# Start-up order: weight and table loads on the sync queue, the entry layer norms on VectorE, and the places of their square roots on ScalarE

A Trainium2 kernel in raw Bass, reviewed for correctness before it was run.

## The reference

~~~python
import functools
import jax, jax.numpy as jnp
from jax import lax
import numpy as np
D_MODEL = 1024
BATCH = 1
SEQ = 512
DEPTH = 1
DEC_BATCH = 8
DEC_SEQ = 8
PAST_LEN = 4096
PAGE_SIZE = 128
CONV_CH = D_MODEL // 2
CONV_WIDTH = 31
N_HEADS = 8
HEAD_DIM = (D_MODEL // 2) // N_HEADS
ATT_W = N_HEADS * HEAD_DIM
N_IDX_HEADS = 8
IDX_DIM = 64
IDX_TOPK_MAX = 256
Q_BLOCK = 128
N_GROUPS = 4
EXPERTS_PER_GROUP = 8
N_EXPERTS = N_GROUPS * EXPERTS_PER_GROUP
TOP_K_IN_GROUP = 2
D_EXPERT = D_MODEL // 4
PLE_DIM = 256
LN_EPS = 1e-5
DEEPNORM_ALPHA = (2.0 * DEPTH) ** 0.25
DEEPNORM_BETA = (8.0 * DEPTH) ** -0.25
IDX_SCALE = (N_IDX_HEADS * IDX_DIM) ** -0.5
IN_SIZES = (CONV_CH, CONV_CH, ATT_W, ATT_W, ATT_W, N_IDX_HEADS * IDX_DIM, IDX_DIM, N_IDX_HEADS, D_MODEL, D_MODEL)
IN_COLS = sum(IN_SIZES)
IN_SPLITS = tuple(int(c) for c in np.cumsum(IN_SIZES)[:-1])
kernel_name = 'hybrid_conv_dsa_hmoe_deepnorm_step'
def layer_norm(x, g, b):
    xf = x.astype(jnp.float32)
    mu = jnp.mean(xf, axis=-1, keepdims=True)
    var = jnp.mean(jnp.square(xf - mu), axis=-1, keepdims=True)
    y = (xf - mu) * lax.rsqrt(var + LN_EPS) * g.astype(jnp.float32) + b.astype(jnp.float32)
    return y.astype(x.dtype)
def causal_depthwise_conv(buf, w, b):
    y = lax.conv_general_dilated(buf, w[:, None, :].astype(buf.dtype), window_strides=(1,), padding='VALID',
                                 dimension_numbers=('NWC', 'WIO', 'NWC'), feature_group_count=buf.shape[-1])
    return y + b
def indexer_scores(qi, wi, ki):
    s = jax.nn.relu(jnp.einsum('bqhd,bsd->bqhs', qi, ki).astype(jnp.float32))
    return jnp.einsum('bqhs,bqh->bqs', s, wi.astype(jnp.float32)) * IDX_SCALE
def select_keys(scores, q_pos, topk):
    key_pos = jnp.arange(scores.shape[-1])
    admissible = key_pos[None, None, :] <= q_pos[None, :, None]
    masked = jnp.where(admissible, scores, -jnp.inf)
    _, idx = lax.top_k(masked, topk)
    valid = idx <= q_pos[None, :, None]
    return idx, valid
def gather_rows(a, idx):
    return jax.vmap(lambda ab, ib: ab[ib])(a, idx)
def attend_selected(q, kg, vg, valid):
    logits = jnp.einsum('bqhd,bqkhd->bqhk', q, kg).astype(jnp.float32) * (HEAD_DIM ** -0.5)
    logits = jnp.where(valid[:, :, None, :], logits, -jnp.inf)
    p = jax.nn.softmax(logits, axis=-1).astype(vg.dtype)
    return jnp.einsum('bqhk,bqkhd->bqhd', p, vg)
def sparse_attention_prompt(q, k, v, qi, ki, wi):
    B, T = q.shape[0], q.shape[1]
    qblk = min(Q_BLOCK, T)
    nb = T // qblk
    topk = min(IDX_TOPK_MAX, T // 4)
    def blockify(a):
        return jnp.moveaxis(a.reshape((B, nb, qblk) + a.shape[2:]), 1, 0)
    def one_block(args):
        q_b, qi_b, wi_b, start = args
        q_pos = start + jnp.arange(qblk)
        idx, valid = select_keys(indexer_scores(qi_b, wi_b, ki), q_pos, topk)
        return attend_selected(q_b, gather_rows(k, idx), gather_rows(v, idx), valid)
    starts = jnp.arange(nb) * qblk
    out = lax.map(one_block, (blockify(q), blockify(qi), blockify(wi), starts))
    return jnp.moveaxis(out, 0, 1).reshape(q.shape)
def sparse_attention_sample(q, k_new, v_new, qi, ki_new, wi, cache_k, cache_v, cache_kidx, page_table, layer):
    B, T = q.shape[0], q.shape[1]
    page = cache_k.shape[2]
    past = page_table.shape[1] * page
    ki_past = cache_kidx[layer, page_table].reshape(B, past, IDX_DIM)
    ki_all = jnp.concatenate([ki_past, ki_new.astype(ki_past.dtype)], axis=1)
    q_pos = past + jnp.arange(T)
    topk = min(IDX_TOPK_MAX, (past + T) // 4)
    idx, valid = select_keys(indexer_scores(qi, wi, ki_all), q_pos, topk)
    is_past = idx < past
    pidx = jnp.minimum(idx, past - 1)
    phys = jnp.take_along_axis(page_table, (pidx // page).reshape(B, -1), axis=1).reshape(pidx.shape)
    off = pidx % page
    nidx = jnp.clip(idx - past, 0, T - 1)
    sel = is_past[..., None, None]
    kg = jnp.where(sel, cache_k[layer, phys, off], gather_rows(k_new, nidx))
    vg = jnp.where(sel, cache_v[layer, phys, off], gather_rows(v_new, nidx))
    return attend_selected(q, kg, vg, valid)
def token_mixing(h, conv_prefix, attend_fn, w_in, b_gate, conv_w, conv_b, lnc_g, lnc_b, w_conv_out, w_attn_out, w_o):
    B, T, _ = h.shape
    a_glu, b_glu, q, k, v, qi, ki, wi, g_c, g_a = jnp.split(h @ w_in, IN_SPLITS, axis=-1)
    glu = a_glu * jax.nn.sigmoid(b_glu)
    buf = jnp.concatenate([conv_prefix.astype(glu.dtype), glu], axis=1)
    c = jax.nn.silu(layer_norm(causal_depthwise_conv(buf, conv_w, conv_b), lnc_g, lnc_b))
    conv_branch = c @ w_conv_out
    q = q.reshape(B, T, N_HEADS, HEAD_DIM)
    k = k.reshape(B, T, N_HEADS, HEAD_DIM)
    v = v.reshape(B, T, N_HEADS, HEAD_DIM)
    qi = qi.reshape(B, T, N_IDX_HEADS, IDX_DIM)
    o = attend_fn(q, k, v, qi, ki, wi)
    attn_branch = o.reshape(B, T, ATT_W) @ w_attn_out
    gc = jax.nn.sigmoid(g_c + b_gate[:D_MODEL])
    ga = jax.nn.sigmoid(g_a + b_gate[D_MODEL:])
    mix = (gc * conv_branch + ga * attn_branch) @ w_o
    return mix, k, v, ki, buf[:, -(CONV_WIDTH - 1):]
def hier_moe(x, w_rg, b_rg, w_re, b_re, w_eg, w_eu, w_ed):
    N = x.shape[0]
    gl = (x @ w_rg).astype(jnp.float32) + b_rg.astype(jnp.float32)
    pg = jax.nn.softmax(gl, axis=-1)
    grp = jnp.argmax(gl, axis=-1)
    el = ((x @ w_re).astype(jnp.float32) + b_re.astype(jnp.float32)).reshape(N, N_GROUPS, EXPERTS_PER_GROUP)
    el_g = jnp.take_along_axis(el, grp[:, None, None], axis=1)[:, 0]
    top_p, top_i = lax.top_k(jax.nn.softmax(el_g, axis=-1), TOP_K_IN_GROUP)
    top_p = top_p / jnp.sum(top_p, axis=-1, keepdims=True)
    gate = jnp.take_along_axis(pg, grp[:, None], axis=1) * top_p
    eid = grp[:, None] * EXPERTS_PER_GROUP + top_i
    combine = jnp.sum(jax.nn.one_hot(eid, N_EXPERTS, dtype=jnp.float32) * gate[..., None], axis=1)
    hg = jnp.einsum('nd,edf->nef', x, w_eg)
    hu = jnp.einsum('nd,edf->nef', x, w_eu)
    hidden = jax.nn.silu(hg) * hu * combine[..., None].astype(x.dtype)
    return jnp.einsum('nef,efd->nd', hidden, w_ed)
def channel_stage(x1, p, w_rg, b_rg, w_re, b_re, w_eg, w_eu, w_ed, w_pg, w_pp, ln2_g, ln2_b):
    B, T, D = x1.shape
    ffn = hier_moe(x1.reshape(B * T, D), w_rg, b_rg, w_re, b_re, w_eg, w_eu, w_ed).reshape(B, T, D)
    ple = jax.nn.sigmoid(x1 @ w_pg) * (p @ w_pp)
    return layer_norm(DEEPNORM_ALPHA * x1 + ffn + ple, ln2_g, ln2_b)
def setup_inputs(seed: int = 0) -> dict:
    key = jax.random.key(seed)
    ks = jax.random.split(key, 40)
    f32 = jnp.float32
    def nrm(i, shape, scale):
        return jax.random.normal(ks[i], shape, f32) * scale
    n_pages = PAST_LEN // PAGE_SIZE
    n_used = DEC_BATCH * n_pages
    n_pool = n_used + max(1, n_used // 4)
    page_table = jax.random.permutation(ks[0], n_pool)[:n_used].reshape(DEC_BATCH, n_pages).astype(jnp.int32)
    L = DEPTH
    return {
        'x_prompt': nrm(1, (BATCH, SEQ, D_MODEL), 1.0),
        'x_sample': nrm(2, (DEC_BATCH, DEC_SEQ, D_MODEL), 1.0),
        'cache_k': nrm(3, (L, n_pool, PAGE_SIZE, N_HEADS, HEAD_DIM), 1.0),
        'cache_v': nrm(4, (L, n_pool, PAGE_SIZE, N_HEADS, HEAD_DIM), 1.0),
        'cache_kidx': nrm(5, (L, n_pool, PAGE_SIZE, IDX_DIM), 1.0),
        'state_conv': nrm(6, (L, DEC_BATCH, CONV_WIDTH - 1, CONV_CH), 0.5),
        'page_table': page_table,
        'p_prompt': nrm(7, (L, BATCH, SEQ, PLE_DIM), 1.0),
        'p_sample': nrm(8, (L, DEC_BATCH, DEC_SEQ, PLE_DIM), 1.0),
        'ln0_g': 1.0 + nrm(9, (D_MODEL,), 0.02),
        'ln0_b': nrm(10, (D_MODEL,), 0.02),
        'w_in': nrm(11, (L, D_MODEL, IN_COLS), D_MODEL ** -0.5),
        'b_gate': nrm(12, (L, 2 * D_MODEL), 0.1),
        'conv_w': nrm(13, (L, CONV_WIDTH, CONV_CH), CONV_WIDTH ** -0.5),
        'conv_b': nrm(14, (L, CONV_CH), 0.02),
        'lnc_g': 1.0 + nrm(15, (L, CONV_CH), 0.02),
        'lnc_b': nrm(16, (L, CONV_CH), 0.02),
        'w_conv_out': nrm(17, (L, CONV_CH, D_MODEL), CONV_CH ** -0.5),
        'w_attn_out': nrm(18, (L, ATT_W, D_MODEL), ATT_W ** -0.5),
        'w_o': nrm(19, (L, D_MODEL, D_MODEL), DEEPNORM_BETA * D_MODEL ** -0.5),
        'ln1_g': 1.0 + nrm(20, (L, D_MODEL), 0.02),
        'ln1_b': nrm(21, (L, D_MODEL), 0.02),
        'w_rg': nrm(22, (L, D_MODEL, N_GROUPS), D_MODEL ** -0.5),
        'b_rg': nrm(23, (L, N_GROUPS), 0.01),
        'w_re': nrm(24, (L, D_MODEL, N_EXPERTS), D_MODEL ** -0.5),
        'b_re': nrm(25, (L, N_EXPERTS), 0.01),
        'w_eg': nrm(26, (L, N_EXPERTS, D_MODEL, D_EXPERT), D_MODEL ** -0.5),
        'w_eu': nrm(27, (L, N_EXPERTS, D_MODEL, D_EXPERT), D_MODEL ** -0.5),
        'w_ed': nrm(28, (L, N_EXPERTS, D_EXPERT, D_MODEL), DEEPNORM_BETA * D_EXPERT ** -0.5),
        'w_pg': nrm(29, (L, D_MODEL, D_MODEL), D_MODEL ** -0.5),
        'w_pp': nrm(30, (L, PLE_DIM, D_MODEL), DEEPNORM_BETA * PLE_DIM ** -0.5),
        'ln2_g': 1.0 + nrm(31, (L, D_MODEL), 0.02),
        'ln2_b': nrm(32, (L, D_MODEL), 0.02),
    }
def reference(x_prompt, x_sample, cache_k, cache_v, cache_kidx, state_conv, page_table, p_prompt, p_sample,
              ln0_g, ln0_b, w_in, b_gate, conv_w, conv_b, lnc_g, lnc_b, w_conv_out, w_attn_out, w_o,
              ln1_g, ln1_b, w_rg, b_rg, w_re, b_re, w_eg, w_eu, w_ed, w_pg, w_pp, ln2_g, ln2_b):
    hp = layer_norm(x_prompt, ln0_g, ln0_b)
    hs = layer_norm(x_sample, ln0_g, ln0_b)
    kp_l, vp_l, kip_l, cp_l = [], [], [], []
    ks_l, vs_l, kis_l, cs_l = [], [], [], []
    for l in range(DEPTH):
        mix_w = (w_in[l], b_gate[l], conv_w[l], conv_b[l], lnc_g[l], lnc_b[l], w_conv_out[l], w_attn_out[l], w_o[l])
        ffn_w = (w_rg[l], b_rg[l], w_re[l], b_re[l], w_eg[l], w_eu[l], w_ed[l], w_pg[l], w_pp[l], ln2_g[l], ln2_b[l])
        zero_prefix = jnp.zeros((hp.shape[0], CONV_WIDTH - 1, CONV_CH), hp.dtype)
        mix_p, k_p, v_p, ki_p, c_p = token_mixing(hp, zero_prefix, sparse_attention_prompt, *mix_w)
        x1p = layer_norm(DEEPNORM_ALPHA * hp + mix_p, ln1_g[l], ln1_b[l])
        hp = channel_stage(x1p, p_prompt[l], *ffn_w)
        sample_attend = functools.partial(sparse_attention_sample, cache_k=cache_k, cache_v=cache_v,
                                          cache_kidx=cache_kidx, page_table=page_table, layer=l)
        mix_s, k_s, v_s, ki_s, c_s = token_mixing(hs, state_conv[l], sample_attend, *mix_w)
        x1s = layer_norm(DEEPNORM_ALPHA * hs + mix_s, ln1_g[l], ln1_b[l])
        hs = channel_stage(x1s, p_sample[l], *ffn_w)
        kp_l.append(k_p); vp_l.append(v_p); kip_l.append(ki_p); cp_l.append(c_p)
        ks_l.append(k_s); vs_l.append(v_s); kis_l.append(ki_s); cs_l.append(c_s)
    new_k_prompt = jnp.stack(kp_l)
    new_v_prompt = jnp.stack(vp_l)
    new_kidx_prompt = jnp.stack(kip_l)
    new_conv_prompt = jnp.stack(cp_l)
    new_k_sample = jnp.stack(ks_l)
    new_v_sample = jnp.stack(vs_l)
    new_kidx_sample = jnp.stack(kis_l)
    new_conv_sample = jnp.stack(cs_l)
    return (hp, hs, new_k_prompt, new_v_prompt, new_kidx_prompt, new_conv_prompt,
            new_k_sample, new_v_sample, new_kidx_sample, new_conv_sample)
_drawn_inputs = setup_inputs
def setup_inputs(seed=0):
    import zlib
    import numpy as np
    out = dict(_drawn_inputs(seed))
    spreads = {}
    factors = {'b_gate': 5.451,
     'conv_b': 4.188,
     'lnc_g': 7.607,
     'lnc_b': 8.0,
     'b_rg': 32.265,
     'b_re': 6.689,
     'ln2_g': 24.126,
     'ln2_b': 22.912,
     'cache_k': 3.455,
     'cache_kidx': 2.823}
    for name, (base, spread) in spreads.items():
        noise = np.random.default_rng([zlib.crc32(name.encode()), seed]).standard_normal(out[name].shape)
        drawn = base * np.exp(spread * noise) if base else spread * noise
        out[name] = __import__('jax').numpy.asarray(drawn.astype(out[name].dtype))
    for name, factor in factors.items():
        out[name] = (out[name] * factor).astype(out[name].dtype)
    return out
~~~

## The kernel before

This version passed the check below.

Parts that the change does not touch are left out, as marked.

~~~python
from contextlib import ExitStack
import numpy as np
import concourse.bass as bass
from concourse import mybir
F32 = mybir.dt.float32
I32 = mybir.dt.int32
U32 = mybir.dt.uint32
ALU = mybir.AluOpType
ACT = mybir.ActivationFunctionType
AX = mybir.AxisListType
P = 128
D = 1024
KC = D // P
NP = 512
NB, NQ = 8, 8
NS = NB * NQ
N = NP + NS
HN = N // 2
PT = NP // P
TILES = [(t * P, P) for t in range(PT)] + [(NP, NS)]
NT = len(TILES)
H, HD = 8, 64
CC = H * HD // P
CW = 31
PRE = CW - 1
PAGES, PG, NPOOL = 32, 128, 320
PAST = PAGES * PG
HALF = PAST // 2
WORK = HALF + NQ // 2
TOPS = 256
TOPP = 128
NG, EG, NE, F = 4, 8, 32, 256
FC = F // P
PLE = 256
EPS = 1e-5
GQ = 4
NGR = NS // GQ
KEYS = TOPS + NS
ALPHA = 2.0 ** 0.25
ISC = float((H * HD) ** -0.5)
ASC = float(HD ** -0.5)
NEG = -3.0e38
TAKEN = -3.3e38
CUT = -3.2e38
FAR = -1.0e30
C_A, C_B, C_Q, C_K, C_V, C_QI, C_KI, C_GC, C_GA = 0, 512, 1024, 1536, 2048, 2560, 3072, 3144, 4168
GW = 256
WSLOTS = 3
RING = 4
TR = 4
KXS = 6
KXP = 8
BLK = 64
NOVER = (2 * N - NE) // (BLK + 1)
NBLK = NE + NOVER
XR = 6
YR = 4
EARLY = (NOVER + 1) // 2
OVERS = [k // 2 if k % 2 == 0 else EARLY + k // 2 for k in range(NOVER)]
# ... lines 60 to 70 left out
BLOCKS = block_order()
POS = {b: p for p, b in enumerate(BLOCKS)}
# ... lines 73 to 106 left out
CONST, CCOL = constants()
UNITS = PT * H
PCONV = 2
GATES = [[("gcP", g, c), ("gcS", g, c)] for g in range(4) for c in range(2)]
BY_VECTOR = 8
MICRO = ("T", "KQ", "QK", "EX", "PT", "PV", "OS", "croot", "lroot")
# ... lines 113 to 151 left out
TENSOR = {"T": 1.2, "KQ": 0.0, "QK": 3.2, "EX": 0.0, "PT": 0.8, "PV": 3.1, "OS": 1.0}
SCALAR = {"ncS": 0.7, "ncP": 0.7, "gcP": 0.5, "gcS": 0.5, "gaP": 0.5, "gaS": 0.5, "cv": 0.7, "cn": 4.2, "pv": 0.3, "cbP": 0.5, "cbS": 0.5, "abP": 0.7, "oT": 0.4, "abS": 0.4, "abT": 0.4,
          "T": 1.15, "EX": 1.9, "PT": 0.5, "croot": 1.5}
VECTOR = {"cstat": 1.2, "cnorm": 0.8, "csilu": 0.8, "cbP": 0.45, "cbS": 0.45, "abP": 1.5, "abT": 0.9, "osum": 0.8, "max": 1.1, "sum": 0.2, "om": 0.8, "KQ": 2.3, "weigh": 0.5, "conv": 1.03, "bias": 0.4}
ENDING = [("abP", 0, 0), ("oT",), ("abP", 0, 1), ("abS", 0), ("abP", 1, 0), ("abT", 0), ("abP", 1, 1),
# ... lines 157 to 312 left out
ATTENTION, VJOBS = interleaved()
WO_ORDER = (0, 3, 1, 2)
def schedule():
    jobs = []
    jobs += [("vec",)]
    def turned(i, *pages):
        return [("kxT", i, p, s) for p in pages for s in range(2)]
    jobs += turned(0, 0, 1) + [("hT", PT, 0), ("hT", PT, 1)] + turned(0, 2) + [("kw", PT)] + turned(0, *range(3, KXP))
    jobs += [("qiS", 0)] + turned(1, 0) + [("kiS",), ("qiT", 0), ("wcol",)] + turned(1, 1)
    jobs += [("scn",)] + turned(1, 2) + [("scnew",)] + turned(1, *range(3, KXP))
    jobs += [("sc", i, c, b) for c in range(4) for b in range(4) for i in range(2)]
    jobs += [("hT", t, s) for t in range(PT) for s in range(2)]
    jobs += [("kiP",)] + [("kw", t) for t in range(PT)]
# ... lines 326 to 356 left out
JOBS = schedule()
RINGED = [j for j in JOBS if j[0] not in MICRO]
NUM = {j: n for n, j in enumerate(RINGED)}
TURN = {}
# ... lines 361 to 365 left out
TKINDS = ("pi", "qk", "cbP", "cbS", "abP", "abT", "wo", "woS", "pg", "pgS", "pp")
PAIRED = [("woS", 0), ("woS", 1), ("pgS", 0), ("pgS", 1)]
TNUM = {}
for _j in RINGED:
    if _j[0] in TKINDS:
        TNUM[_j] = len(TNUM)
TJOBS = list(TNUM)
LATE = {j: n for n, j in enumerate(j for j in TJOBS if j[0] in ("wo", "woS", "pg", "pgS", "pp"))}
TAKEN_AT = {}
for _j in TJOBS:
    if _j[0] != "qk":
        TAKEN_AT[_j] = len(TAKEN_AT) + 1
LN_ORDER = [PT] + list(range(PT))
WGROUPS = ([(C_KI, 72, ("kw", PT), ("kw", PT - 1)), (C_QI, GW, ("qiS", 0), ("qiP", 0, 1)), (C_QI + GW, GW, ("qiT", 0), ("qiP", 1, 1))]
           + [(at + g * GW, GW, (kind + "P", g, 0), (kind + "S", g, 1))
              for kind, at, n in (("b", C_B, 2), ("a", C_A, 2), ("k", C_K, 2), ("q", C_Q, 2), ("gc", C_GC, 4), ("ga", C_GA, 4)) for g in range(n)]
           + [(C_V + g * GW, GW, ("v", g, 0), ("vS", 0)) for g in range(2)]
           + [(g * GW, GW, ("cbP", g, 0), ("cbS", g, 1), "w_conv_out") for g in range(4)]
           + [(g * GW, 2 * GW, ("abP", g, 0), ("abP", g + 1, 1), "w_attn_out") for g in (0, 2)]
           + [(g * GW, GW, ("wo", g, 0), ("woS", WO_ORDER.index(g) // 2), "w_o") for g in range(3)]
           + [(g * GW, GW, ("pg", g, 0), ("pgS", g // 2), "w_pg") for g in range(4)]
           + [(g * GW, GW, ("pp", g, 0), ("pp", g, NT - 1), "w_pp") for g in range(4)])
WGROUPS.sort(key=lambda group: NUM[group[2]])
LAST_USE = [NUM[group[3]] for group in WGROUPS]
assert LAST_USE == sorted(LAST_USE)
GROUP_OF = {}
for _n, _g in enumerate(WGROUPS):
    _kind = _g[2][0]
    GROUP_OF[{"kw": ("ki",), "qiT": ("qi", 1)}.get(_kind, (_kind.rstrip("PS"),) + _g[2][1:2])] = _n
WKINDS = ("qiP", "kiP", "kw", "bP", "bS", "aP", "aS", "kP", "kS", "qP", "qS", "v", "gcP", "gcS", "gaP", "gaS",
          "cbP", "cbS", "abP", "abS", "wo", "pg", "pp")
def group_of(job):
    kind = job[0]
    if kind in ("kiP", "kw"):
        return GROUP_OF[("ki",)]
    if kind in ("abP", "abS"):
        return GROUP_OF[("ab", job[1] // 2 * 2 if kind == "abP" else 2 * job[1])]
    return GROUP_OF[(kind.rstrip("PS"), job[1])]
CHUNKS = [(0, 80), (80, 160), (160, 224), (224, TOPS)]
MAP_AT = {1: 21, 2: 46}
CLEN = PRE + NP + NB * (PRE + NQ) - PRE
PRODUCTS = {}
_beside = RINGED[NUM[("bP", 1, 0)]:NUM[("offs",)]]
_pace = sum(cost(_j) for _j in _beside) / (PCONV * CW + 0.5)
_n, _due = 0, 0.0
for _j in _beside:
    _due += cost(_j) / _pace
    _take = min(int(_due), PCONV * CW - _n)
    PRODUCTS[_j] = range(_n, _n + _take)
    _n += _take
    _due -= _take
assert _n == PCONV * CW
GROUP_AT = {g[2]: n for n, g in enumerate(WGROUPS)}
PG0 = GROUP_AT[("pg", 0, 0)]
ROOT_BEFORE = {("kxT", 0, 0, 0): 0, ("kxT", 0, 7, 0): 1, ("kxT", 1, 2, 0): 2, ("kxT", 1, 5, 0): 3, ("sc", 0, 0, 0): 4}
def query_loads():
    before = {n: [] for n in range(len(WGROUPS))}
    place = {j: i for i, j in enumerate(JOBS)}
    n = WSLOTS
    for k in range((NGR - BY_VECTOR) * GQ):
        g, j = divmod(k, GQ)
        at = place[("KQ", BY_VECTOR + g - 1, j)] if g else place[("QK", BY_VECTOR - 1)]
        while place[RINGED[LAST_USE[n - WSLOTS]]] < at:
            n += 1
        before[n].append(k)
    return before
QUERIES_BEFORE = query_loads()
def hold(eng, passed, signal, value):
    eng.wait_ge(signal, value)
    eng.sem_inc(passed, 1)
def program(nc, I, O, S):
    ctx = ExitStack()
    with ctx:
        KB = 256
        arena = ctx.enter_context(nc.sbuf_tensor("arena", [P, 207 * KB + 128], F32))
        top = [0]
        def view(at, shape):
            n = int(np.prod(shape))
            ap = arena[:, at:at + n]
            if len(shape) == 2:
                ap = ap.rearrange("p (a b) -> p a b", b=shape[1])
            elif len(shape) == 3:
                ap = ap.rearrange("p (a b c) -> p a b c", b=shape[1], c=shape[2])
            elif len(shape) == 4:
                ap = ap.rearrange("p (a b c d) -> p a b c d", b=shape[1], c=shape[2], d=shape[3])
            return ap
        def take(*shape):
            at = top[0]
            top[0] += (int(np.prod(shape)) + 7) // 8 * 8
            assert top[0] <= 207 * KB + 128, (shape, top[0] / KB)
            return view(at, shape)
        def sem(name):
            return ctx.enter_context(nc.semaphore(name))
        cst = take(CONST.shape[1])
        C = {k: cst[:, a:a + n] for k, (a, n) in CCOL.items()}
        ident = C["ident"]
        st = take(2, 6)
        mv = take(4)
        sm = take(16)
        mv8 = take(8)
        um = take(4, 4)
        gate = take(NT, 2)
        ht_at = top[0]
        hT = take(KC, N)
        wring = take(WSLOTS, KC, GW)
        x_at = top[0]
        mixT = take(KC, N)
# ... lines 473 to 509 left out
        ptf = take(PAGES)
        pti = take(PAGES).bitcast(I32)
        pgi = take(2).bitcast(I32)
        kxi = take(2, KXP).bitcast(I32)
# ... lines 514 to 563 left out
        eset = [ra(3 * KC * F), rb(3 * KC * F), rb(3 * KC * F)]
        w_at = x_at - WSLOTS * KC * GW
        over_up = [view(ht_at + i * 2 * KC * F, (KC, 2, F)) for i in range(2)]
        over_down = view(ht_at + 4 * KC * F, (FC, D))
        assert ht_at + KC * N == w_at and 5 * KC * F <= KC * N + WSLOTS * KC * GW
        wo3 = view(ki_at + NT * D, (KC, GW))
        def wide_slot(i):
# ... lines 571 to 578 left out
        ys = view(ys_at, (YR, 512))
        rc = region(ys_at, ys_at + 3 * D)
        xT = rk_(3, 4, P)
        sig = rk_(P)
        act_ = rk_(P)
        hid = rk_(2, P)
        hidT = rk_(2, P)
        cmp_ = rk_(NOVER, NE)
        in_block = xT.rearrange("p a b c -> p (a b c)")[:, 0:2 * NT * NBLK].rearrange("p (n b) -> p n b", b=NBLK)
        in_place = xT.rearrange("p a b c -> p (a b c)")[:, 2 * NT * NBLK:2 * NT * (NBLK + BLK)].rearrange("p (n i) -> p n i", i=BLK)
        pT = rb(PLE // P, N)
        ptok = ra(NT - 1, PLE)
        ptoks = view(x_at + 3 * KC * F, (PLE,))
        wr = rb(KC, NG + NE)
        br = rb(NG + NE)
        rl = rc(NT, NG + NE)
        r1 = rc(NT, NG + NE)
        r2 = rc(NT, NG + NE)
        rr = [rc(NT) for _ in range(12)]
        member = C["qrow"][:, 0:3 * NT * NE].rearrange("p (a t e) -> p a t e", a=3, t=NT)
        ranks = rc((NT + 1) * NE)
        blocks = rc(4, NE)
        over = rk_(NT, NE)
        table = rb(NOVER)
        turns = rb(NOVER + 2)
        again = rb(3, NOVER)
        widx = rb(2, NOVER).bitcast(I32)
        slots = rb(2, NT).bitcast(I32)
        pairid = rb(2, NT).bitcast(I32)
        plist = rb(NBLK)
        prows = rb(NBLK)
        slist = rb(NBLK).bitcast(I32)
        glist = rb(NBLK).bitcast(I32)
        beside = rb(2, GW)
        half_of = rc(2, 2, NT).bitcast(U32)
        halff = rc(2, 2 * NT)
        pidf = rc(2 * NT)
        pgk = rc(NT, GW)
        ytok = view(x_at, (NT, 2, D))
        assert x_at + NT * 2 * D <= ki_at
        spot = view(tbuf_at, (NT, 2, P))
        assert 6 * D <= 3 * KC * F + 3 * D
        def handed(job, width, rows):
            if job in LATE:
                half = LATE[job] % (2 * TR)
                return tbuf[0:rows, half // 2, half % 2 * GW:half % 2 * GW + width]
            return tbuf[0:rows, TNUM[job] % TR, 0:width]
        PS = [ctx.enter_context(nc.psum_tensor(f"ps{i}", [P, 512], F32)) for i in range(8)]
        ident_in = sem("ident_in")
        const_in = sem("const_in")
        norm_in = sem("norm_in")
        vec_in = sem("vec_in")
        x_in = [sem("x_in0"), sem("x_in1")]
        norm_step = sem("norm_step")
        h_ready = sem("h_ready")
        var_ready = sem("var_ready")
        root_ready = sem("root_ready")
        h_out = [sem("h_out0"), sem("h_out1")]
        w_in_ = [sem(f"w_in{i}") for i in range(WSLOTS)]
        full = sem("full")
        drained = sem("drained")
        pages_in = sem("pages_in")
        kx_in = [sem(f"kx_in{i}") for i in range(KXS)]
        kxi_ready = sem("kxi_ready")
        z_ready = sem("z_ready")
        w2_ready = sem("w2_ready")
        summed = sem("summed")
        st_out = sem("st_out")
        kt_out = [sem("kt_out0"), sem("kt_out1")]
        taken = sem("taken")
        glu_ready = sem("glu_ready")
        nc_out = sem("nc_out")
        lists_ready = sem("lists_ready")
        bias_ready = sem("bias_ready")
        qs_ready = sem("qs_ready")
        qz_clear = sem("qz_clear")
        qz_ready = sem("qz_ready")
        vpad_ready = sem("vpad_ready")
        max_ready = sem("max_ready")
        exp_done = sem("exp_done")
        p_ready = sem("p_ready")
        prod_ready = sem("prod_ready")
        conv_add = sem("conv_add")
        page_ready = sem("page_ready")
        hot_step = sem("hot_step")
        row_ready = sem("row_ready")
        conv_ready = sem("conv_ready")
        conv_dve = sem("conv_dve")
        cnorm_ready = sem("cnorm_ready")
        csilu_ready = sem("csilu_ready")
        idx_ready = sem("idx_ready")
        k_in = [sem(f"k_in{j}") for j in range(GQ)]
        v_in = [sem(f"v_in{j}") for j in range(GQ)]
        q_out = sem("q_out")
        qb_in = [sem(f"qb_in{j}") for j in range(GQ)]
        kq_mul = sem("kq_mul")
        kq_done = sem("kq_done")
        ps_clear = sem("ps_clear")
        k_turned = sem("k_turned")
        k_act = sem("k_act")
        lg_full = sem("lg_full")
# ... lines 680 to 705 left out
        xt_drained = sem("xt_drained")
        u_full = sem("u_full")
        s_done = sem("s_done")
        a_done = sem("a_done")
        hid_ready = sem("hid_ready")
        y_full = sem("y_full")
        ht_full = sem("ht_full")
        ht_drained = sem("ht_drained")
        y_act = sem("y_act")
        y_out = [sem(f"y_out{i}") for i in range(YR)]
        ln2_in = sem("ln2_in")
        pairs_ready = sem("pairs_ready")
        plist_full = sem("plist_full")
        yt_in = [sem(f"yt_in{i}") for i in range(NT)]
        y_ready = sem("y_ready")
        spot_ready = sem("spot_ready")
        sum_full = sem("sum_full")
        spread_ready = sem("spread_ready")
        deviation_ready = sem("deviation_ready")
        out_done = sem("out_done")
        passed = {e: sem(f"{e}_passed") for e in ("pool", "pe", "act", "dve", "sp")}
        block = ctx.enter_context(nc.Block())
        @block.sync
        def _(sp):
            sp.dma_start(pgi, I["pt_cols"]).then_inc(pages_in, 16)
            sp.dma_start(xt[0:NS, 0, :], I["x_sample"]).then_inc(x_in[0], 16)
            sp.dma_start(cst[:, 0:P], I["const"][:, 0:P]).then_inc(ident_in, 16)
            sp.dma_start(lng, I["ln0_g"].rearrange("(a d) -> a d", a=1).to_broadcast([P, D])).then_inc(norm_in, 16)
            sp.dma_start(lnb, I["ln0_b"].rearrange("(a d) -> a d", a=1).to_broadcast([P, D])).then_inc(norm_in, 16)
            def load_x(i):
                t = LN_ORDER[i]
                at, rows = TILES[t]
                src = I["x_prompt"][at:at + rows, :] if t < PT else I["x_sample"]
                sp.dma_start(xt[0:rows, i % 2, :], src).then_inc(x_in[i % 2], 16)
            def load_w(n):
                if n >= WSLOTS:
                    sp.wait_ge(full, LAST_USE[n - WSLOTS] + 1)
                at, cols = WGROUPS[n][:2]
                if len(WGROUPS[n]) == 4:
                    src = I["w_in"].rearrange("(p k) c -> p k c", k=KC)
                elif WGROUPS[n][4] == "w_pg":
                    src = I["w_pg"].rearrange("(p k) c -> p k c", k=KC)
                else:
                    src = I[WGROUPS[n][4]].rearrange("(k p) c -> p k c", p=P)
                slot = wide_slot(n % WSLOTS) if cols > GW else wring[:, n % WSLOTS, 0:src.shape[1], 0:cols]
                sp.dma_start(slot, src[:, :, at:at + cols]).then_inc(w_in_[n % WSLOTS], 16)
            def load_expert(e):
                s = e % 3
                sp.dma_start(eset[s][:, 0:2 * KC * F], I["w_gu"][e * P:(e + 1) * P, :]).then_inc(up_in[s], 16)
                sp.dma_start(eset[s][:, 2 * KC * F:], I["w_dn"][e * P:(e + 1) * P, :]).then_inc(down_in[s], 16)
            load_w(0)
            load_w(1)
            sp.dma_start(cst[:, P:], I["const"][:, P:]).then_inc(const_in, 16)
            load_w(2)
            load_x(1)
            sp.dma_start(pti, I["pt_rows"]).then_inc(const_in, 16)
            for i, t in enumerate(LN_ORDER):
                at, rows = TILES[t]
                sp.wait_ge(h_ready, i + 1)
                sp.dma_start(S["h"][at:at + rows, :], ht[0:rows, i, :]).then_inc(h_out[i % 2], 16)
                if i + 2 < NT:
                    load_x(i + 2)
            sp.dma_start(O["conv_s"][:, 0:PRE - NQ, :], I["state"].rearrange("(b r) c -> b r c", b=NB)[:, NQ:, :]).then_inc(stdone, 16)
            def load_queries(k):
                n = BY_VECTOR * GQ + k
                if k == 0:
                    sp.wait_ge(q_out, 16)
                    sp.wait_ge(lg_full, BY_VECTOR)
                if k >= GQ:
                    sp.wait_ge(kq_mul, k - GQ + 1)
                sp.dma_start(qb[:, k % GQ, :], S["q"][n:n + 1, :].to_broadcast([P, H * HD])).then_inc(qb_in[k % GQ], 16)
            for n in range(WSLOTS, len(WGROUPS)):
                for k in QUERIES_BEFORE[n]:
                    load_queries(k)
                if WGROUPS[n][2] == ("wo", 0, 0):
                    sp.wait_ge(full, after("cbS", 3, 1))
                    sp.dma_start(ptok, I["p_prompt"].rearrange("(t p) c -> p t c", p=P)).then_inc(p_in, 16)
                    sp.dma_start(ptoks[0:NS], I["p_sample"]).then_inc(p_in, 16)
                if WGROUPS[n][2] == ("wo", 1, 0):
                    sp.wait_ge(pv_done, NGR)
                    sp.dma_start(wo3, I["w_o"].rearrange("(k p) c -> p k c", p=P)[:, :, 3 * GW:]).then_inc(wo3_in, 16)
                    for i in range(2):
                        sp.wait_ge(h_out[i], 16 * (3 - i))
                    for t, (at, rows) in enumerate(TILES):
                        sp.dma_start(hres[0:rows, t, :], S["h"][at:at + rows, :]).then_inc(hres_in, 16)
                if WGROUPS[n][2] == ("pg", 0, 0):
                    sp.wait_ge(taken, TAKEN_AT[("abP", 3, 1)])
                    sp.wait_ge(st_out, 32 * NT)
                    sp.dma_start(lng1, I["ln1_g"].rearrange("(a d) -> a d", a=1).to_broadcast([P, D])).then_inc(ln_in, 16)
                    sp.dma_start(lnb1, I["ln1_b"].rearrange("(a d) -> a d", a=1).to_broadcast([P, D])).then_inc(ln_in, 16)
                    sp.dma_start(wr, I["w_r"].rearrange("(p k) c -> p k c", k=KC)).then_inc(wr_in, 16)
                    sp.dma_start(br, I["b_r"].rearrange("(a d) -> a d", a=1).to_broadcast([P, NG + NE])).then_inc(wr_in, 16)
                    sp.dma_start(pairid, I["pairid"]).then_inc(wr_in, 16)
                    for t in range(PT - 1):
                        sp.wait_ge(x1_ready, t + 1)
                        sp.dma_start(S["x1"][t * P:t * P + P, :], hres[:, t, :]).then_inc(x1_out, 16)
                    for m in range(n, n + WSLOTS):
                        load_w(m)
                    for t in range(PT - 1, NT):
                        at, rows = TILES[t]
                        sp.wait_ge(x1_ready, t + 1)
                        sp.dma_start(S["x1"][at:at + rows, :], hres[0:rows, t, :]).then_inc(x1_out, 16)
                    sp.wait_ge(full, after("woS", 1))
                    for e in range(3):
                        load_expert(e)
                    sp.dma_start(lng1, I["ln2_g"].rearrange("(a d) -> a d", a=1).to_broadcast([P, D])).then_inc(ln2_in, 16)
                    sp.dma_start(lnb1, I["ln2_b"].rearrange("(a d) -> a d", a=1).to_broadcast([P, D])).then_inc(ln2_in, 16)
                if not PG0 <= n < PG0 + WSLOTS:
                    load_w(n)
            for e in range(3, NE):
                sp.wait_ge(y_full, POS[("base", e - 3)] + 1)
# ... lines 817 to 838 left out
        def _(pl):
# ... lines 840 to 843 left out
            for i in range(2):
                for j in range(KXP):
# ... lines 846 to 849 left out
                    if m >= KXS:
                        o = m - KXS
                        pl.wait_ge(full, after("kxT", o // KXP, o % KXP, 1))
                    pl.indirect_dma_start(kx[m % KXS], None, src,
                                          bass.IndirectOffsetOnAxis(ap=kxi[:, i, j:j + 1], axis=0)
                                          ).then_inc(kx_in[m % KXS], 16)
            pl.wait_ge(full, after("sc", 1, 3, 3))
            nc.gpsimd.memset(gluP[:, :, 0:PRE], 0.0).then_inc(glu_ready, 1)
            pl.wait_ge(glu_ready, 1)
# ... lines 859 to 978 left out
        def _(pe):
# ... lines 980 to 984 left out
            def group(job):
                if job in GROUP_AT:
                    n = GROUP_AT[job]
                    pe.wait_ge(w_in_[n % WSLOTS], 16 * (n // WSLOTS + 1))
                if job[0] in WKINDS and job[:2] != ("wo", 3):
                    group.slot = group_of(job) % WSLOTS
            def weights(c0, c1):
                return wring[:, group.slot, :, c0:c1]
# ... lines 993 to 1007 left out
            def slot_of(kind, g):
                return wring[:, GROUP_OF[(kind, g)] % WSLOTS, :, 0:GW]
            pairs = []
            def head_sums(c, b):
                pe.wait_ge(drained, after("sc", 1, c, b))
                for i in range(2):
                    nb = 4 * i + b
# ... lines 1015 to 1090 left out
            for job in JOBS:
# ... lines 1092 to 1256 left out
                elif kind == "qiS":
                    pe.wait_ge(drained, after("hT", PT, 1))
                    pe.wait_ge(w_in_[GROUP_OF[("qi", 1)] % WSLOTS], 16)
                    mm = paired_rows(ps, hT, [slot_of("qi", i) for i in range(2)])
                elif kind == "qiT":
# ... lines 1262 to 1276 left out
                elif kind == "wcol":
                    pe.wait_ge(z_ready, 1)
                    mm = nc.tensor.matmul(ps[:, 0:NB], zsel[0:NS, :], C["bsel"][0:NS, :], start=True, stop=True)
                elif kind == "kxT":
                    i, p, s = a
                    m = i * KXP + p
                    if s == 0:
                        pe.wait_ge(kx_in[m % KXS], 16 * (m // KXS + 1))
                    for j in range(4):
                        o = (4 * s + j) * P
                        mm = nc.tensor.transpose(ps[:, j * P:j * P + P], kx[m % KXS][:, o:o + P], ident)
                elif kind == "sc":
                    i, c, b = a
                    if job == ("sc", 0, 0, 0):
                        pe.wait_ge(drained, after("kxT", 1, KXP - 1, 1))
                        pe.wait_ge(w2_ready, NB)
                    if i == 0:
# ... lines 1294 to 1428 left out
        def _(act):
# ... lines 1430 to 1488 left out
            for job in JOBS:
# ... lines 1490 to 1503 left out
                ps = PS[n % RING]
                if job in ROOT_BEFORE:
                    i = ROOT_BEFORE[job]
                    root(i, TILES[LN_ORDER[i]][1])
                act.wait_ge(full, n + 1)
# ... lines 1509 to 1535 left out
                elif kind == "wcol":
                    ins = nc.scalar.activation(wcol, ps[:, 0:NB], cp)
                elif kind == "kxT":
                    i, p, s = a
                    k0 = p * 8 + 4 * s
                    ins = nc.scalar.activation(kiT[i].rearrange("p b g k -> p (b g) k")[:, :, k0:k0 + 4],
                                               ps.rearrange("p (j g) -> p g j", j=4), cp)
                elif kind == "sc":
                    i, c, b = a
                    if 4 * c + b >= 2:
# ... lines 1546 to 1697 left out
                    at, rows = TILES[a[1]]
                    act.wait_ge(drained, n + 1)
                    act.dma_start(O["v_p"][at:at + rows, :], vtok[0:rows, a[1], :]).then_inc(st_out, 16)
                if kind == "vS":
                    act.wait_ge(drained, n + 1)
                    act.dma_start(O["v_s"], vtok[0:NS, PT, :]).then_inc(st_out, 16)
            def sigmoid_act(p):
                act.wait_ge(u_full, p + 1)
                if p:
                    act.wait_ge(a_done, p)
                nc.scalar.activation(sig, PS[2 + p % 2][:, 0:P], ACT.Sigmoid).then_inc(s_done, 1)
            def rows_act(p):
                act.wait_ge(y_full, p + 1)
                if p >= YR:
                    act.wait_ge(y_out[p % YR], 16 * (p // YR))
                nc.scalar.activation(ys[:, p % YR, :], PS[5 + p % 2][:, :], cp).then_inc(y_act, 1)
            act.wait_ge(glist_ready, 1)
            for p in range(NBLK):
                sigmoid_act(p)
                if p:
                    rows_act(p - 1)
            rows_act(NBLK - 1)
            for t in range(NT):
                rows = TILES[t][1]
                act.wait_ge(spread_ready, t + 1)
                nc.scalar.activation(um[0:rows, t % 4, 3:4], um[0:rows, t % 4, 2:3], ACT.Sqrt).then_inc(deviation_ready, 1)
        @block.vector
        def _(dve):
            steps = [0]
            def step(ins):
                steps[0] += 1
                ins.then_inc(norm_step, 1)
                dve.wait_ge(norm_step, steps[0])
            def entry_norm(t):
                rows = TILES[LN_ORDER[t]][1]
                x, h = xt[0:rows, t % 2, :], ht[0:rows, t, :]
                dve.wait_ge(x_in[t % 2], 16 * (t // 2 + 1))
                nc.vector.bn_stats(st[0:rows, 0, :], x[:, 0:512])
                step(nc.vector.bn_stats(st[0:rows, 1, :], x[:, 512:1024]))
                step(nc.vector.bn_aggr(mv[0:rows, 0:2], st[0:rows]))
                nc.vector.tensor_scalar(mv[0:rows, 2:3], mv[0:rows, 1:2], EPS, None, ALU.add).then_inc(var_ready, 1)
                dve.wait_ge(root_ready, t + 1)
                step(nc.vector.reciprocal(mv[0:rows, 2:3], mv[0:rows, 3:4]))
                step(nc.vector.tensor_scalar(h, x, mv[0:rows, 0:1], mv[0:rows, 2:3], ALU.subtract, ALU.mult))
                if t == 0:
                    dve.wait_ge(norm_in, 32)
                step(nc.vector.tensor_tensor(h, h, lng[0:rows], ALU.mult))
                nc.vector.tensor_tensor(h, h, lnb[0:rows], ALU.add).then_inc(h_ready, 1)
            entry_norm(0)
            dve.wait_ge(ident_in, 16)
            dve.wait_ge(const_in, 32)
            dve.wait_ge(drained, after("kw", PT))
            nc.vector.tensor_tensor(zsel[0:NS, :].rearrange("p (a h q) -> p a h q", a=2, h=H),
                                    C["qsel"][0:NS, :].rearrange("p (a h q) -> p a h q", a=2, h=H),
                                    kw[0:NS, NT - 1, 64:72].unsqueeze(1).unsqueeze(3).to_broadcast([NS, 2, H, NQ]),
                                    ALU.mult).then_inc(z_ready, 1)
            entry_norm(1)
            dve.wait_ge(drained, after("wcol"))
            for b in range(NB):
                nc.vector.tensor_scalar(w2[:, b, :], C["w2mask"][:, b * 32:(b + 1) * 32], wcol[:, b:b + 1], None,
                                        ALU.mult).then_inc(w2_ready, 1)
            entry_norm(2)
            entry_norm(3)
            entry_norm(4)
            dve.wait_ge(drained, after("scnew"))
            step(nc.vector.tensor_tensor(work[:, HALF:], scn, C["newmask"], ALU.add))
            for c in range(4):
                dve.wait_ge(summed, 4 * c + 4)
                step(nc.vector.tensor_scalar(work[:, c * 512:(c + 1) * 512], PS[4 + c][:, :], ISC, None, ALU.mult))
            L = [lst[:, i, :] for i in range(8)]
            V = nc.vector
            page, key, row = L[0], L[1], L[2]
            step(V.tensor_copy(ptf, pti))
            for r in range(TOPS // 8):
                m = vals[:, r * 8:r * 8 + 8]
                step(V.max(m, work))
                V.max_index(idxu[:, r * 8:r * 8 + 8], m, work)
                step(V.match_replace(work, m, work, TAKEN))
                for c0, c1 in CHUNKS:
                    if c1 == r * 8 + 8:
                        sub = idxu[:, c0:c1]
                        V.tensor_scalar(L[5].bitcast(U32)[:, c0:c1], sub, 63, None, ALU.bitwise_and)
                        step(V.tensor_scalar(L[4].bitcast(U32)[:, c0:c1], sub, 6, None, ALU.logical_shift_right))
                        step(V.tensor_copy(page[:, c0:c1], L[4].bitcast(U32)[:, c0:c1]))
                        n = CHUNKS.index((c0, c1))
                        if n:
                            dve.wait_ge(row_ready, n)
                        V.tensor_tensor(view(hot_at, (PAGES, c1 - c0)), page[:, c0:c1].unsqueeze(1).to_broadcast([P, PAGES, c1 - c0]),
                                        C["pagecol"].unsqueeze(2).to_broadcast([P, PAGES, c1 - c0]), ALU.is_equal).then_inc(page_ready, 1)
                        V.tensor_scalar(key[:, c0:c1], sub, 2.0, C["par"], ALU.mult, ALU.add)
                        step(V.tensor_scalar(L[6][:, c0:c1], L[5].bitcast(U32)[:, c0:c1], 2.0, C["par"], ALU.mult, ALU.add))
            v0, k0, reven = vals[0:NS], key[0:NS], row[0:NS]
            v1, k1, rodd = L[4][0:NS], L[5][0:NS], L[6][0:NS]
            V.tensor_copy(v1, vals[NS:P, ::-1])
            step(V.tensor_copy(k1, key[NS:P, ::-1]))
            c0, c1 = L[3][0:NS], L[7][0:NS]
            V.tensor_tensor(c0, v0, v1, ALU.is_equal)
            step(V.tensor_tensor(c1, k0, k1, ALU.is_lt))
            step(V.tensor_tensor(c0, c0, c1, ALU.mult))
            step(V.tensor_tensor(c1, v0, v1, ALU.is_gt))
            step(V.tensor_tensor(c0, c0, c1, ALU.add))
            dve.wait_ge(row_ready, len(CHUNKS))
            step(V.scalar_tensor_tensor(row, row, float(PG), L[6], ALU.mult, ALU.add))
            step(V.tensor_copy(rodd, row[NS:P, ::-1]))
            step(V.tensor_tensor(reven, reven, rodd, ALU.subtract))
            step(V.tensor_tensor(reven, reven, c0, ALU.mult))
            V.tensor_tensor(rodd, reven, rodd, ALU.add).then_inc(lists_ready, 1)
            step(V.tensor_tensor(k0, k0, k1, ALU.subtract))
            step(V.tensor_tensor(k0, k0, c0, ALU.mult))
            step(V.tensor_tensor(k0, k0, k1, ALU.add))
            dve.wait_ge(vpad_ready, 1)
            V.tensor_scalar(bias[0:NS, 0:TOPS], k0, float(PAST), FAR, ALU.is_ge, ALU.mult)
            step(V.tensor_tensor(newsel[0:NS], k0.unsqueeze(1).to_broadcast([NS, NQ, TOPS]),
                                 C["newkey"][0:NS].unsqueeze(2).to_broadcast([NS, NQ, TOPS]), ALU.is_equal))
            step(V.tensor_reduce(sm[0:NS, 0:NQ], newsel[0:NS], AX.X, ALU.add))
            own = bias[0:NS, TOPS:KEYS]
            step(V.tensor_tensor(own.rearrange("p (b q) -> p b q", b=NB), C["bsel"][0:NS].unsqueeze(2).to_broadcast([NS, NB, NQ]),
                                 sm[0:NS, 0:NQ].unsqueeze(1).to_broadcast([NS, NB, NQ]), ALU.mult))
            V.tensor_scalar(own, own, 1.0, -FAR, ALU.subtract, ALU.mult).then_inc(bias_ready, 1)
            def slot(job, width, rows=P):
                dve.wait_ge(drained, NUM[job] + 1)
                return handed(job, width, rows)
            dve.wait_ge(drained, after("offs"))
# ... lines 1821 to 1861 left out
            def head_score(t, h):
# ... lines 1863 to 1866 left out
                wi = kw[:, t, 64 + h:65 + h]
                sc = pbias[t]
                tb = slot(("pi", t, h), w)
                if h == 0:
                    V.tensor_scalar(sc, tb, wi, None, ALU.mult).then_inc(taken, 1)
                else:
                    V.scalar_tensor_tensor(sc, tb, wi, sc, ALU.mult, ALU.add).then_inc(taken, 1)
                dve.wait_ge(taken, TAKEN_AT[("pi", t, h)])
            def select_round(t, r):
                w = (t + 1) * P
                sc = pbias[t]
                if r == 0:
                    step(V.tensor_scalar(sc, sc, ISC, None, ALU.mult))
                    step(V.tensor_tensor(sc[:, w - P:w], sc[:, w - P:w], C["causal"], ALU.add))
                step(V.max(mv8, sc))
                step(V.match_replace(sc, mv8, sc, TAKEN))
            def unit(u):
                t = u // H
# ... lines 1885 to 1913 left out
            for job in VJOBS:
# ... lines 1915 to 1921 left out
                elif kind == "bias":
                    sc = pbias[a[0]]
                    step(V.tensor_scalar(sc, sc, CUT, FAR, ALU.is_gt, ALU.mult))
                elif kind == "unit":
                    unit(*a)
# ... lines 1927 to 2190 left out
def kernel(**inputs):
# ... lines 2192 to 2196 left out
    arrays = {
# ... lines 2198 to 2201 left out
        "pt_rows": np.tile(np.repeat(pt, NQ, 0), (2, 1)), "pt_cols": pt.reshape(2, P).T,
# ... lines 2203 to 2217 left out
    I = {k: nc.dram_tensor("in_" + k, v.shape, mybir.dt.from_np(v.dtype), kind="ExternalInput").ap() for k, v in arrays.items()}
# ... lines 2219 to 2221 left out
    O = {k: nc.dram_tensor("out_" + k, s, F32, kind="ExternalOutput").ap() for k, s in outs.items()}
    S = {"x1": nc.dram_tensor("scr_x1", [N, D], F32, kind="Internal").ap(),
         "ypair": nc.dram_tensor("scr_ypair", [2 * N, D], F32, kind="Internal").ap(),
         "h": nc.dram_tensor("scr_h", [N, D], F32, kind="Internal").ap(),
         "q": nc.dram_tensor("scr_q", [NS, H * HD], F32, kind="Internal").ap()}
# ... lines 2227 to 2235 left out
~~~

## The change

The change gets the sample tokens to the indexer's key scoring sooner. All three first weight groups are loaded ahead of the constants and the next activation tile, and the page table gets a semaphore of its own, so VectorE no longer waits for it early. VectorE forms the query weights `w2` straight after the sample tile's norm, and norms the four prompt tiles afterwards. ScalarE takes the matching square roots between the first scoring jobs instead of between the page transposes.

~~~diff
--- before.py
+++ after.py
@@ -416,9 +416,9 @@
     _due -= _take
 assert _n == PCONV * CW
 GROUP_AT = {g[2]: n for n, g in enumerate(WGROUPS)}
 PG0 = GROUP_AT[("pg", 0, 0)]
-ROOT_BEFORE = {("kxT", 0, 0, 0): 0, ("kxT", 0, 7, 0): 1, ("kxT", 1, 2, 0): 2, ("kxT", 1, 5, 0): 3, ("sc", 0, 0, 0): 4}
+ROOT_BEFORE = {("kxT", 0, 0, 0): 0, ("sc", 0, 0, 0): 1, ("sc", 0, 0, 2): 2, ("sc", 0, 1, 0): 3, ("sc", 0, 1, 2): 4}
 def query_loads():
     before = {n: [] for n in range(len(WGROUPS))}
     place = {j: i for i, j in enumerate(JOBS)}
     n = WSLOTS
@@ -625,8 +625,9 @@
             return tbuf[0:rows, TNUM[job] % TR, 0:width]
         PS = [ctx.enter_context(nc.psum_tensor(f"ps{i}", [P, 512], F32)) for i in range(8)]
         ident_in = sem("ident_in")
         const_in = sem("const_in")
+        table_in = sem("table_in")
         norm_in = sem("norm_in")
         vec_in = sem("vec_in")
         x_in = [sem("x_in0"), sem("x_in1")]
         norm_step = sem("norm_step")
@@ -752,14 +753,14 @@
             def load_expert(e):
                 s = e % 3
                 sp.dma_start(eset[s][:, 0:2 * KC * F], I["w_gu"][e * P:(e + 1) * P, :]).then_inc(up_in[s], 16)
                 sp.dma_start(eset[s][:, 2 * KC * F:], I["w_dn"][e * P:(e + 1) * P, :]).then_inc(down_in[s], 16)
-            load_w(0)
-            load_w(1)
+            for n in range(WSLOTS):
+                load_w(n)
             sp.dma_start(cst[:, P:], I["const"][:, P:]).then_inc(const_in, 16)
-            load_w(2)
+            sp.wait_ge(w_in_[WSLOTS - 1], 16)
             load_x(1)
-            sp.dma_start(pti, I["pt_rows"]).then_inc(const_in, 16)
+            sp.dma_start(pti, I["pt_rows"]).then_inc(table_in, 16)
             for i, t in enumerate(LN_ORDER):
                 at, rows = TILES[t]
                 sp.wait_ge(h_ready, i + 1)
                 sp.dma_start(S["h"][at:at + rows, :], ht[0:rows, i, :]).then_inc(h_out[i % 2], 16)
@@ -1744,30 +1745,29 @@
                 step(nc.vector.tensor_tensor(h, h, lng[0:rows], ALU.mult))
                 nc.vector.tensor_tensor(h, h, lnb[0:rows], ALU.add).then_inc(h_ready, 1)
             entry_norm(0)
             dve.wait_ge(ident_in, 16)
-            dve.wait_ge(const_in, 32)
+            dve.wait_ge(const_in, 16)
             dve.wait_ge(drained, after("kw", PT))
             nc.vector.tensor_tensor(zsel[0:NS, :].rearrange("p (a h q) -> p a h q", a=2, h=H),
                                     C["qsel"][0:NS, :].rearrange("p (a h q) -> p a h q", a=2, h=H),
                                     kw[0:NS, NT - 1, 64:72].unsqueeze(1).unsqueeze(3).to_broadcast([NS, 2, H, NQ]),
                                     ALU.mult).then_inc(z_ready, 1)
-            entry_norm(1)
             dve.wait_ge(drained, after("wcol"))
             for b in range(NB):
                 nc.vector.tensor_scalar(w2[:, b, :], C["w2mask"][:, b * 32:(b + 1) * 32], wcol[:, b:b + 1], None,
                                         ALU.mult).then_inc(w2_ready, 1)
-            entry_norm(2)
-            entry_norm(3)
-            entry_norm(4)
+            for i in range(1, NT):
+                entry_norm(i)
             dve.wait_ge(drained, after("scnew"))
             step(nc.vector.tensor_tensor(work[:, HALF:], scn, C["newmask"], ALU.add))
             for c in range(4):
                 dve.wait_ge(summed, 4 * c + 4)
                 step(nc.vector.tensor_scalar(work[:, c * 512:(c + 1) * 512], PS[4 + c][:, :], ISC, None, ALU.mult))
             L = [lst[:, i, :] for i in range(8)]
             V = nc.vector
             page, key, row = L[0], L[1], L[2]
+            dve.wait_ge(table_in, 16)
             step(V.tensor_copy(ptf, pti))
             for r in range(TOPS // 8):
                 m = vals[:, r * 8:r * 8 + 8]
                 step(V.max(m, work))
~~~

## The check

The check is the build for the chip, then a run in the instruction-level simulator with its race detector on. The run must end, and the outputs must be finite and agree with the reference within bounds. The ways it can end:

A. it passes
B. a data race: two accesses to the same memory (SBUF, PSUM or DRAM) that nothing orders, a PSUM bank conflict among them
C. a semaphore race: a wait that different increments can meet, or an increment or clear that is not ordered with a wait and can change what the wait sees
D. deadlock or hang: instructions wait on each other for ever, whether the build finds the cycle, the simulator stops, or the run times out
E. NaN or inf turns up in an output or on the way
F. wrong values: finite, but they differ from the reference by more than the check allows
G. a read of memory that was never written or still holds another tile's data, or an access out of bounds
H. the build refuses the kernel: no space, an operand or instruction that the hardware rules do not allow, or a check of the builder such as low-precision accumulation
I. the chip stops the program with an error

## The review, before the run

**Cycle between ScalarE and VectorE (the largest risk).** `entry_norm(i)` raises `var_ready`, then stops at `dve.wait_ge(root_ready, t + 1)`. ScalarE serves root i where `ROOT_BEFORE` puts it.
- Roots 1 to 4 now sit before `("sc",0,0,0)`, `("sc",0,0,2)`, `("sc",0,1,0)` and `("sc",0,1,2)`. The job list runs c, then b, then i, so these four keys exist and stand in rising order.
- TensorE's first scoring job needs `pe.wait_ge(w2_ready, NB)`. Had `w2` stayed behind `entry_norm(1)`, any job before root 1 that needs `w2` would close a cycle. The change moves the `w2` loop ahead of `for i in range(1, NT)`. `w2` then needs only `wcol` drained, and that job stands before `sc` on ScalarE.
- After `w2`, norms 1 to 4 need only `x_in` and `root_ready`. VectorE waits for no TensorE result until `scnew`, which is drained before any `sc`, so ScalarE waiting for `var_ready` cannot wait on itself.
- Banks `PS[4 + c]` are four separate banks for c = 0..3, so late VectorE reads of them do not hold the sums back.

**Sync queue.** It now blocks on `sp.wait_ge(w_in_[WSLOTS - 1], 16)`.
- `load_w(2)` is already issued and has no wait of its own, since n < `WSLOTS`. It is the only increment of that semaphore so far; the next, from group 5, comes after this wait in the same program. Sixteen is the full completion count.
- The loop over `LN_ORDER` then waits for `h_ready` 1 to 5. h_ready 5 needs root 4, at `("sc",0,1,2)`. Groups from 3 on load only after that loop, but jobs up to there use only the ki and two qi groups, all loaded. The prompt `hT` and `kiP` jobs come after every `sc`. No cycle.

**`const_in` and `table_in`.** The constants give 16 and VectorE waits for 16. The table gives 16 on `table_in`, and `dve.wait_ge(table_in, 16)` stands directly before `V.tensor_copy(ptf, pti)`, the visible read of `pti`. A leftover wait for `const_in` at 32 on another engine would hang, but no other shown line waits on it. TensorE's use of `C["bsel"]` in `wcol` follows `z_ready`, which follows the constants.

**`xt` slots.** Tile i uses slot i % 2.
- Waits on `x_in[0]` are 16, 32, 48 for i = 0, 2, 4; on `x_in[1]` they are 16, 32 for i = 1, 3.
- Each reload follows `sp.wait_ge(h_ready, i + 1)`, after the last read of that slot. Safe.

**`mv`, `st`.** ScalarE writes `mv` column 3 after `var_ready`; VectorE's previous read of it ended in a `step`. Norms 2 to 4 already ran back to back, so norms 1 and 2 adjoining adds no new hazard.

**`ht`.** There is one slot per norm, `ht[0:rows, t, :]`, so nothing is reused.

**Weakened implied orders.** `w2_ready` no longer implies norm 1, and the `kxT` drains no longer imply roots 1 to 3. That would matter only for memory shared with `xt`. Before the change, norm 4 was still running as `("sc",0,0,0)` began, so `xt` slot 0 already had to survive into scoring. Slot 1 could be exposed only if the `sc` output lay exactly on it, which nothing suggests. By `("sc",1,3,3)`, where GpSimd clears `gluP`, root 4 is implied through the ring of `drained`, as before.

**Resources and numerics.** One more semaphore leaves roughly 140 to 150 in use, of the 256 on the core, of which some are reserved. Shapes and arithmetic are unchanged.

**Least trust.** The memory map left out around `xt`, for the twelve `sc` jobs that now run before root 4.

Chances: A 91%, B 3%, C 1%, D 3%, E 0.3%, F 0.7%, G 0.5%, H 0.4%, I 0.1%.
Forecast: A.

## The result

The version passed the check. It also gave the right result on a Trainium2 chip.

## An earlier try

An earlier version of this change failed with a semaphore race:

~~~text
SemaphoreRace: DVE (I-9367) waits for semaphore $101 const_in >= 16, which can be met by SP (I-60) (incremented it to 16) and also by SP (I-63) (incremented it to 32): on hardware the wait may pass after either.
~~~

From that version to this one:

~~~diff
--- before.py
+++ after.py
@@ -620,18 +620,19 @@
         assert 6 * D <= 3 * KC * F + 3 * D
         def handed(job, width, rows):
             if job in LATE:
                 half = LATE[job] % (2 * TR)
                 return tbuf[0:rows, half // 2, half % 2 * GW:half % 2 * GW + width]
             return tbuf[0:rows, TNUM[job] % TR, 0:width]
         PS = [ctx.enter_context(nc.psum_tensor(f"ps{i}", [P, 512], F32)) for i in range(8)]
         ident_in = sem("ident_in")
         const_in = sem("const_in")
+        table_in = sem("table_in")
         norm_in = sem("norm_in")
         vec_in = sem("vec_in")
         x_in = [sem("x_in0"), sem("x_in1")]
         norm_step = sem("norm_step")
         h_ready = sem("h_ready")
         var_ready = sem("var_ready")
         root_ready = sem("root_ready")
         h_out = [sem("h_out0"), sem("h_out1")]
         w_in_ = [sem(f"w_in{i}") for i in range(WSLOTS)]
@@ -752,19 +753,19 @@
             def load_expert(e):
                 s = e % 3
                 sp.dma_start(eset[s][:, 0:2 * KC * F], I["w_gu"][e * P:(e + 1) * P, :]).then_inc(up_in[s], 16)
                 sp.dma_start(eset[s][:, 2 * KC * F:], I["w_dn"][e * P:(e + 1) * P, :]).then_inc(down_in[s], 16)
             for n in range(WSLOTS):
                 load_w(n)
             sp.dma_start(cst[:, P:], I["const"][:, P:]).then_inc(const_in, 16)
             sp.wait_ge(w_in_[WSLOTS - 1], 16)
             load_x(1)
-            sp.dma_start(pti, I["pt_rows"]).then_inc(const_in, 16)
+            sp.dma_start(pti, I["pt_rows"]).then_inc(table_in, 16)
             for i, t in enumerate(LN_ORDER):
                 at, rows = TILES[t]
                 sp.wait_ge(h_ready, i + 1)
                 sp.dma_start(S["h"][at:at + rows, :], ht[0:rows, i, :]).then_inc(h_out[i % 2], 16)
                 if i + 2 < NT:
                     load_x(i + 2)
             sp.dma_start(O["conv_s"][:, 0:PRE - NQ, :], I["state"].rearrange("(b r) c -> b r c", b=NB)[:, NQ:, :]).then_inc(stdone, 16)
             def load_queries(k):
                 n = BY_VECTOR * GQ + k
@@ -1759,19 +1760,19 @@
                 entry_norm(i)
             dve.wait_ge(drained, after("scnew"))
             step(nc.vector.tensor_tensor(work[:, HALF:], scn, C["newmask"], ALU.add))
             for c in range(4):
                 dve.wait_ge(summed, 4 * c + 4)
                 step(nc.vector.tensor_scalar(work[:, c * 512:(c + 1) * 512], PS[4 + c][:, :], ISC, None, ALU.mult))
             L = [lst[:, i, :] for i in range(8)]
             V = nc.vector
             page, key, row = L[0], L[1], L[2]
-            dve.wait_ge(const_in, 32)
+            dve.wait_ge(table_in, 16)
             step(V.tensor_copy(ptf, pti))
             for r in range(TOPS // 8):
                 m = vals[:, r * 8:r * 8 + 8]
                 step(V.max(m, work))
                 V.max_index(idxu[:, r * 8:r * 8 + 8], m, work)
                 step(V.match_replace(work, m, work, TAKEN))
                 for c0, c1 in CHUNKS:
                     if c1 == r * 8 + 8:
                         sub = idxu[:, c0:c1]
~~~

## Which parts matter

Each of these was run through the same check:

- the change without its part at lines 756 to 761 (from `load_w(0)`) of the kernel before: failed with a semaphore race ("SemaphoreRace: DVE (I-9366) waits for semaphore $101 const_in >= 16, which can be met by SP (I-59) (incremented it to 16) and also by SP (I-62) (incremented it to 32): on hardware the wait may pass after either.")
- the change without its part at lines 1748 to 1748 (from `dve.wait_ge(const_in, 32)`) of the kernel before: deadlocked ("DeadlockException: Deadlock detected! / simulate(): machine quiescent with 21 timeline(s) still parked — deadlock: /   core 0 I-2200: parked on DeviceAcquire { device: Engine { engine: PE, component: WAIT_STAGE }, role: OTHER, parts: DeviceParts { mask: 65535, mode: 0 } }")

## Why

**Start-up semaphores: settled by runs.** In the passing version `const_in` has one visible increment, the constants' 16, and VectorE waits with `dve.wait_ge(const_in, 16)`. The page table counts on `table_in`, waited for directly before `step(V.tensor_copy(ptf, pti))`. Each threshold can be met by one load only.

The earlier try left both loads on `const_in`, with waits at 16 and later 32. Nothing made sync's second load follow VectorE's first wait: `sp.wait_ge(w_in_[WSLOTS - 1], 16)` concerns a weight load. The tool reported that the wait at 16 "can be met by SP (I-60) (incremented it to 16) and also by SP (I-63) (incremented it to 32)". The Trainium skill's "DMA: Bandwidth & Descriptors" gives the reason: a transfer's engines finish independently, so increments of two loads in flight can mix to reach 16. The kernel before was sound on one semaphore because its shown wait asked for 32, the total of both.

Leaving out the sync-queue part puts the table back on `const_in` while VectorE waits at 16, and the same race returns. That version would also never raise `table_in`; the race was reported first.

Leaving out the lowered threshold gives the opposite slip. Sync raises `const_in` to 16. VectorE, after `entry_norm(0)`, waits for 32 before its `z_ready` multiply, and no visible instruction supplies the rest. TensorE's later `wcol` job waits on `z_ready`. This is a count that never arrives, not a cycle. The deadlock message shows a TensorE instruction parked, which fits, but it names no semaphore.

**Reuse that is ordered.** `x_in[0]` also serves several loads. `load_x(2)` comes after `sp.wait_ge(h_ready, 1)` in sync's loop, and `h_ready` reaches 1 after `entry_norm(0)` has passed its wait at 16. The same holds for the later reloads. `w_in_[WSLOTS - 1]` holds 16 until group 5, loaded later by the same queue.

**VectorE order against `ROOT_BEFORE`: by reading, not run.** VectorE's order is now `z_ready`, wait for `wcol`, `w2`, norms 1 to 4. ScalarE's is `wcol`, then root 1 before `("sc",0,0,0)`, root 2 before `("sc",0,0,2)`, and so on. TensorE's first `sc` waits for `w2_ready`, which needs no root beyond root 0. So the first `sc` jobs can fill while ScalarE serves root 1.

VectorE's new order needs the new `ROOT_BEFORE`. With the old table, ScalarE would reach root 1 before `("kxT",0,7,0)`, which stands before `wcol`. VectorE stands at the `wcol` wait and raises the second `var_ready` only afterwards, in `entry_norm(1)`. If `root` waits for `var_ready`, as its use implies (its body is left out), ScalarE waits for VectorE and VectorE for ScalarE's own later `wcol`.

In the other direction, `w2` placed after `entry_norm(2)` would also stop. Root 2 stands behind the first four `sc` jobs on ScalarE, and on TensorE the first of those waits for `w2_ready`.

**Not settled.** No run isolates the sync wait on `w_in_[WSLOTS - 1]` or the new `ROOT_BEFORE`. The memory map around `xt` is left out, so its safety against the `sc` jobs rests on the passing result. No timing is shown.

## On a chip

The version also gave the right result on a Trainium2 chip, so this case leaves little open. The Trainium skill's "DMA: Bandwidth & Descriptors" says a transfer's engines finish independently, so one right run does not cover every landing order. The ordering of the constants and the page table rests on the code giving the waits on `const_in` and `table_in` one load each, and on the race detector's pass.

## The review in hindsight

The forecast was right. The two deciding steps were that "`w2` then needs only `wcol` drained, and that job stands before `sc` on ScalarE", and the pairing of 16 with 16 on `const_in` and on `table_in`. Its remark that a leftover wait at 32 would hang matches the second run with a part left out.

It left two gaps. The review treated `table_in` as a matter of counts and did not say why a second semaphore is needed. On one semaphore, waits at 16 and 32 count correctly and still race, as the earlier try shows. The shown sync lines reveal this: no wait stands between the two loads that VectorE's first wait must precede.

The cycle paragraph also tested a case that the shown lines do not settle: "Had `w2` stayed behind `entry_norm(1)`, any job before root 1 that needs `w2` would close a cycle." The condition is right, but no such job is shown: the one visible wait on `w2_ready` is at the first `sc`, behind root 1. The cases that can be read from the shown lines are the old `ROOT_BEFORE` with the new VectorE order, and `w2` behind `entry_norm(2)`. The job list and VectorE's program show both, apart from the left-out body of `root`.

## What to carry to other kernels

When a wait on a shared DMA semaphore is lowered from the total to a part, check that every later load on that semaphore is issued only after the wait has passed or after the loads that it counts have landed; otherwise give the load its own semaphore. When a load moves to another semaphore, change the increment and every threshold together: here one half left out gave a race and the other half a deadlock. Correct counts alone do not rule out a semaphore race.
